# A change to a kernel

A Trainium2 kernel in Tile for eight cores. Each change is traced through the code before it is run; then its result is given, and at the end why.

## The inputs

From the reference program:

~~~python
D_MODEL = 1024
BATCH = 1
SEQ = 128
DEPTH = 1
DEC_BATCH = 1
DEC_SEQ = 512
PAST_LEN = 128
GRID_W = 64
N_FOUR_GROUPS = 4
FOUR_GROUP = 128
FOUR_W = N_FOUR_GROUPS * FOUR_GROUP
N_HEADS = 4
HEAD_K = 128
HEAD_V = 128
HGRN_K_W = N_HEADS * HEAD_K
HGRN_V_W = N_HEADS * HEAD_V
D_FF = 2816
CHUNK = 32
N_MOD = 9
EPS = 1e-6
IN_COLS = FOUR_W + 3 * HGRN_K_W + 2 * HGRN_V_W + 2 * D_MODEL
kernel_name = "hybrid_fnet_hgrn2_macaron_diffusion_step"
_drawn_inputs = setup_float32
def setup_float32(seed: int = 0) -> dict:
    key = jax.random.key(0)
    ks = jax.random.split(key, 17)
    n = jax.random.normal
    f32 = jnp.float32
    return {
        "x_prompt": n(ks[0], (BATCH, SEQ, D_MODEL), f32),
        "x_sample": n(ks[1], (DEC_BATCH, DEC_SEQ, D_MODEL), f32),
        "state_hgrn": 0.5 * n(ks[2], (DEC_BATCH, DEPTH, 2, N_HEADS, HEAD_K, HEAD_V), f32),
        "c": n(ks[3], (DEC_BATCH, D_MODEL), f32),
        "c_ctx": n(ks[4], (D_MODEL,), f32),
        "w_mod": 0.5 * D_MODEL ** -0.5 * n(ks[5], (DEPTH, D_MODEL, N_MOD * D_MODEL), f32),
        "b_mod": 0.01 * n(ks[6], (DEPTH, N_MOD * D_MODEL), f32),
        "norm_pre": 1.0 + 0.05 * n(ks[7], (DEPTH, 3, D_MODEL), f32),
        "norm_post": 1.0 + 0.05 * n(ks[8], (DEPTH, 3, D_MODEL), f32),
        "ffn_w_in": D_MODEL ** -0.5 * n(ks[9], (DEPTH, 2, D_MODEL, 2 * D_FF), f32),
        "ffn_w_out": D_FF ** -0.5 * n(ks[10], (DEPTH, 2, D_FF, D_MODEL), f32),
        "w_in": D_MODEL ** -0.5 * n(ks[11], (DEPTH, D_MODEL, IN_COLS), f32),
        "w_four": FOUR_W ** -0.5 * n(ks[12], (DEPTH, FOUR_W, D_MODEL), f32),
        "hgrn_gain": 1.0 + 0.05 * n(ks[13], (DEPTH, HGRN_V_W), f32),
        "w_hgrn": HGRN_V_W ** -0.5 * n(ks[14], (DEPTH, HGRN_V_W, D_MODEL), f32),
        "w_out": D_MODEL ** -0.5 * n(ks[15], (DEPTH, D_MODEL, D_MODEL), f32),
        "lb_logits": 0.5 * n(ks[16], (DEPTH + 1, 2, HGRN_K_W), f32),
    }
def setup_float32(seed=0):
    import zlib
    import numpy as np
    out = dict(_drawn_inputs(seed))
    spreads = {}
    factors = {'state_hgrn': 8.0, 'norm_post': 3.451, 'hgrn_gain': 6.248}
    for name, (base, spread) in spreads.items():
        noise = np.random.default_rng([zlib.crc32(name.encode()), seed]).standard_normal(out[name].shape)
        drawn = base * np.exp(spread * noise) if base else spread * noise
        out[name] = __import__('jax').numpy.asarray(drawn.astype(out[name].dtype))
    for name, factor in factors.items():
        out[name] = (out[name] * factor).astype(out[name].dtype)
    return out
def setup_inputs():
    return {k: jnp.asarray(v).astype(jnp.bfloat16) for k, v in setup_float32(0).items()}
~~~

## The kernel

This version passes the check below. Parts that the changes do not touch are left out, as marked.

~~~python
import numpy as np
import concourse.bass as bass
from concourse import mybir
AF = mybir.ActivationFunctionType
ALU = mybir.AluOpType
BF = mybir.dt.bfloat16
F32 = mybir.dt.float32
I32 = mybir.dt.int32
GROUPS = [list(range(8))]
D = 1024
KT = 8
FF = 352
HT = [(0, 128), (128, 128), (256, 96)]
EPS = 1e-6
LEVELS = (64, 32, 16)
SHARE = {
    "W1": "W0", "hT30": "hT10", "hT31": "hT11", "ttok0": "hT10", "ttok1": "hT11", "wo2": "wmB", "wh": "wlg",
    "rcv0_01": "rcv0", "rcv1_01": "rcv1", "rcv0_11": "rcv2", "rcv1_11": "rcv3",
    "rcv0_02": "rcv0", "rcv1_02": "rcv1", "rcv0_12": "rcv2", "rcv1_12": "rcv3", "ya0": "wmB", "ya1": "W0",
    "th": "x00", "lf": "x01", "cc_": "x10", "ct": "x11", "dg0": "x02", "dg1": "x12", "gsnd": "snd0",
    "Dl0": "junk", "Dl1": "junk2", "Dl2": "xo", "ma0": "G1", "mb0": "A2", "ma1": "B2", "sall": "wq", "yr": "k2", "orc": "kf",
    "wmA": "am", "yo0": "xo", "yo1": "wz", "b30x": "b10x", "b31x": "b11x", "osnd": "Eq", "ysnd": "uT",
}
BLK = (0, 1, 3, 4)
def input_shard_spec():
    allax = ("core_a", "core_b", "hbm")
    return {
        "ffn_w_out": (None, None, allax, None),
        "state_hgrn": (None, None, "hbm", ("core_a", "core_b"), None, None),
        "lb_logits": (None, "hbm", ("core_a", "core_b")),
    }
def _tables():
    w = np.arange(512)
    r, c = w // 64, w % 64
    th = 2 * np.pi * ((np.outer(r, r) % 8) / 8.0 + (np.outer(c, c) % 64) / 64.0)
    cl, sl = np.cos(th) / 16, np.sin(th) / 16
    n = np.arange(128)
    thp = 2 * np.pi * (np.outer(n, n) % 128) / 128.0
# ... lines 39 to 42 left out
    for h in range(2):
        half = slice(64 * h, 64 * h + 64)
        ch[h, :, 64 * h:64 * h + 64] = cp[:, half] / 16
        ch[h, :, 128 + 64 * h:192 + 64 * h] = -sp[:, half] / 16
    masks = np.zeros((2, 128, 4, 128))
    s, t = np.meshgrid(np.arange(128), np.arange(128), indexing="ij")
    for li, L in enumerate(LEVELS):
# ... lines 50 to 59 left out
BLK = (0, 1, 3, 4)
class Plan:
    def __init__(self):
        self.ev, self.tasks, self.pe, self.dve, self.n = {}, [], 0.0, 0.0, 0
        self.fill = None
    def spawn(self, gen, bias=0.0, at=0.0):
        self.n += 1
        t = {"g": gen, "ready": at, "bias": bias, "n": self.n, "want": None}
        self.tasks.append(t)
        self._next(t)
    def _next(self, t):
        try:
            w = next(t["g"])
            t["want"] = w if isinstance(w, str) else tuple(w) + (0, 0, 0, True)[len(w):]
        except StopIteration:
            self.tasks.remove(t)
    def done(self, name, lat=0.0):
        self.ev[name] = self.now + lat
    def run(self):
        while self.tasks:
# ... lines 80 to 100 left out
            else:
# ... lines 102 to 107 left out
                if dve:
                    self.dve = max(self.dve, end + (0.2 if pe else 0) if wait else st) + dve
                    if wait:
                        end = max(end, self.dve)
# ... lines 112 to 114 left out
def kernel(tc, ins, outs):
    with tc.manual_schedule():
        _kernel(tc, ins, outs)
def _kernel(tc, ins, outs):
# ... lines 119 to 122 left out
    d_tok = nc.inline_tensor(bf(tok), "t_tok")
# ... lines 124 to 131 left out
    V, A_, P_, T_ = nc.vector, nc.scalar, nc.gpsimd, nc.tensor
    plan = Plan()
# ... lines 134 to 136 left out
    with pool as sb, psb as pb, psd as pd:
        cnt = [0]
        def S(shape, dt=BF, name=None, tag=None, bufs=None):
            cnt[0] += 1
            nm = name or f"t{cnt[0]}"
            kw = {}
            if bufs is not None:
                kw["bufs"] = bufs
            return sb.tile(shape, dt, name=nm, tag=tag or SHARE.get(nm, nm), **kw)
        def big(dt=F32):
            cnt[0] += 1
            return pb.tile([128, 512 if dt == F32 else 1024], dt, name=f"big{cnt[0]}", tag="big")
        def mm(o, l, r, st, sp):
            T_.matmul(o, lhsT=l, rhs=r, start=st, stop=sp)
        def flat(t):
            return t[:].rearrange("p a b -> p (a b)")
        cspecs, copen, K = [], {}, {}
        def coll(name, shapes):
            cspecs.append((name, shapes))
        def cadvance():
            if not cspecs:
                copen.clear()
                return
            name, shapes = cspecs.pop(0)
            tiles = [S(sh, dt, nm) for sh, dt, nm in shapes]
            cm = tc.collective(replica_groups=GROUPS, shared_outs=[t[:] for t in tiles], sems=len(tiles))
            cc = cm.__enter__()
            copen.update(name=name, cm=cm, cc=cc, tiles=tiles, i=0)
        def csend(name, src, pat, gather):
            assert copen["name"] == name, (copen["name"], name)
            i, cc, tl = copen["i"], copen["cc"], copen["tiles"]
            kw = {"repeat" if gather else "rearrange": pat}
            inc = cc.remote_dma_broadcast_einops(tl[i][:], src, remote_sem=cc.sems[i], **kw)
            cc.wait_inc(cc.sems[i], inc, acquire=[tl[i][:]])
            copen["i"] += 1
            if copen["i"] == len(tl):
                copen["cm"].__exit__(None, None, None)
                cadvance()
            return tl[i]
        coll("mA", [([128, 8, 4], F32, "mAe")])
        for b in range(2):
            coll(f"f1{b}", [([128, 8, 4, 40], BF, f"rcv{i}_{b}1") for i in range(2)])
            if b == 0:
                coll("mB", [([128, 8, 14], F32, "mBe")])
        for b in range(2):
            coll(f"h2{b}", [([128, 8, KT, 40], BF, f"hT2{b}")])
        coll("gab", [([128, 8, 2, 80], BF, "grc")])
        coll("y", [([128, 8, 80], BF, "yr")])
        coll("o", [([128, 8, 80], BF, "orc")])
        for b in range(2):
            coll(f"h3{b}", [([128, 8, KT, 40], BF, f"hT3{b}")])
        for b in range(2):
            coll(f"f2{b}", [([128, 8, 4, 40], BF, f"rcv{i}_{b}2") for i in range(2)])
            if b == 0:
                coll("kv", [([128, 8, 128], BF, "sall")])
        for b in range(2):
            coll(f"out{b}", [([40, 8, D], BF, f"ya{b}")])
        cadvance()
        onesd = S([128, 128], BF, "onesd")
        V.memset(onesd[:], 0.5 / D)
        warm = pd.tile([128, 512], F32, name="warm", tag="warm")
        def fill(n):
            for _ in range(n):
                mm(warm[:, 0:128], onesd[:], onesd[:], True, True)
        plan.fill = fill
        ld = nc.sync.dma_start
# ... lines 203 to 226 left out
        def load_ffn(i, split, mid=lambda: None):
            src = ins["ffn_w_in"][0, i].rearrange("(k p) c -> p k c", p=128)
            W = K.pop("W2t") if i else S([128, 2 * KT * FF + 3 * D], BF, f"W{i}")
# ... lines 230 to 233 left out
            def inp(j):
                ld(wg[:, n * j:n * j + n, :], src[:, n * j:n * j + n, bass.ds(pid * FF, FF)])
                ld(wu[:, n * j:n * j + n, :], src[:, n * j:n * j + n, bass.ds(pid * FF + 2816, FF)])
            inp(0)
            def rest():
                for j in range(1, split):
                    inp(j)
                mid()
                ld(wo[:, 0:2, :], ins["ffn_w_out"][0, i, 0:256, :].rearrange("(t p) c -> p t c", p=128))
                ld(wo[0:96, 2, :], ins["ffn_w_out"][0, i, 256:352, :])
            return (wg, wu, wo), rest
        def mid():
            for t in range(3):
                ld(xs[1, t][0][:], xs[1, t][1])
        W1, w1rest = load_ffn(0, 2, mid)
        def gate(t):
            P_.memset(t[0:1, 0, 0:1], 0.0)
        onesh = S([128, 128], BF, "onesh")
# ... lines 252 to 272 left out
        def newton(u, n, nm, rows=128):
            y, a, h = (S([rows, n], F32, nm + c) for c in "yah")
            V.tensor_scalar(y[:].bitcast(I32), u.bitcast(I32), -0.5, float(0x5F3759DF - 0x400000), ALU.mult, ALU.add)
            V.tensor_tensor(a[:], y[:], y[:], op=ALU.mult)
            V.tensor_tensor(a[:], a[:], u, op=ALU.mult)
            V.scalar_tensor_tensor(out=h[:], in0=a[:], scalar=1.5, in1=a[:], op0=ALU.subtract, op1=ALU.mult)
            V.scalar_tensor_tensor(out=y[:], in0=a[:], scalar=1.5, in1=y[:], op0=ALU.subtract, op1=ALU.mult)
            V.scalar_tensor_tensor(out=h[:], in0=a[:], scalar=1.5, in1=h[:], op0=ALU.subtract, op1=ALU.mult)
            V.scalar_tensor_tensor(out=y[:], in0=h[:], scalar=1.5, in1=y[:], op0=ALU.subtract, op1=ALU.mult)
            return y
# ... lines 283 to 287 left out
        A_.activation(cond[:, :, 0], pB[:, 8:16], AF.Silu)
        def mods(p, w, i):
            for k in range(KT):
                mm(p[:, 2 * i:2 * i + 2], w[:, k, 128 * i:128 * i + 128], cond[:, k, :], k == 0, k == KT - 1)
        def mods_send(p, nt, nm):
            own = S([128, nt * 2], F32, nm + "o")
            V.tensor_copy(own[:], p[:, 0:2 * nt])
            return csend(nm, own[:], "R p f -> S p R f", True)
        def mods2(ev, nt, base, nm):
            md = S([128, 8 * nt, 2], F32, nm + "m")
            V.tensor_tensor(md[:], ev[:].rearrange("p r (i t) -> p (r i) t", t=2),
                            prm[:, base:base + 8 * nt].unsqueeze(2).to_broadcast([128, 8 * nt, 2]), op=ALU.add)
            return md
        junk = S([128, D], BF, "junk")
        junk2 = S([128, D], BF, "junk2")
        def sumsq(b, t):
            x_, n = xs[b, t][0], 128 if t < 2 else 64
            if t == 1:
                V.scalar_tensor_tensor(out=junk2[0:n, :], in0=x_[:], scalar=1.0, in1=x_[:], op0=ALU.mult,
                                       op1=ALU.mult, accum_out=ssb[b][0:n, t:t + 1])
            else:
                A_.activation(junk[0:n, :], x_[:], AF.Square, accum_out=ssb[b][0:n, t:t + 1])
        def scale_x(b):
            u = S([128, 3], F32, f"su{b}")
            V.tensor_scalar(u[:], ssb[b][:], 0.5 / D, 0.5 * EPS, ALU.mult, ALU.add)
            r = newton(u[:], 3, f"rn{b}")
            for t in range(3):
                x_, n = xs[b, t][0], 128 if t < 2 else 64
                V.tensor_scalar(x_[:], x_[:], r[0:n, t:t + 1], None, ALU.mult)
        sumsq(0, 0)
        pmA = big()
        fill(12)
        mods(pmA, wmA, 0)
        mods(pmA, wmA, 1)
        evA = mods_send(pmA, 2, "mA")
        P_.memset(W1[0][0:1, 4, 0:1], 0.0)
        w1rest()
        xo = S([80, D], BF, "xo")
        for b in range(2):
            ld(xo[40 * b:40 * b + 32, :], ins["x_sample"][0, bass.ds(pid * 32 + 256 * b, 32), :])
            ld(xo[40 * b + 32:40 * b + 40, :], ins["x_prompt"][0, bass.ds(pid * 8 + 64 * b, 8), :])
        wmB = S([128, KT, 896], BF, "wmB")
        for j in range(2):
            ld(wmB[:, 4 * j:4 * j + 4, :], wm[:, 4 * j:4 * j + 4, bass.ds(pid * 896 + 2048, 896)])
        dirt = S([128, 5], F32, "dirt")
        ld(dirt[:], d_dir[bass.ds(dr, 1), :, :].rearrange("a p c -> p (a c)"))
        wi = ins["w_in"][0].rearrange("(k p) c -> p k c", p=128)
        wz, wq, wv, wu_ = (S([128, KT, 128], BF, n_) for n_ in ("wz", "wq", "wv", "wu_"))
        wgab = S([128, KT, 256], BF, "wgab")
        maskt = S([128, 4, 128], BF, "maskt")
        st0 = S([128, 128], BF, "st0")
        tch = S([128, 256], BF, "tch")
        ttokp = S([128, 256], BF, "ttokp")
        wlg = S([128, KT, 512], BF, "wlg")
        ttok = [S([128, 2, 1024], BF, f"ttok{i}") for i in range(2)]
        wo2 = S([128, KT, D], BF, "wo2")
        wh = S([128, 4, D], BF, "wh")
        wf = S([128, 4, D], BF, "wf")
        sumsq(0, 1)
        sumsq(0, 2)
        fill(20)
        pA = big(BF)
        T_.transpose(pA[:, 0:126], rowsA[:, :], ident[0:126, 0:126])
        prm = S([128, 126], F32, "prm")
# ... lines 352 to 355 left out
        KORD = ((0, 0), (1, 0), (0, 1), (1, 1), (0, 2), (1, 2), (2, 0), (2, 1))
        def x_transposes(b, ks, pt, t):
            x_, n = xs[b, t][0], 128 if t < 2 else 64
            for j, k in enumerate(ks):
                T_.transpose(pt[:, 320 * j + 128 * t:320 * j + 128 * t + n], x_[:, 128 * k:128 * k + 128], ident[0:n, 0:n])
        def x_evac(b, k, pt, j):
            h = hT1[b]
            for ty, o, i_ in ((1, h[:, k, :, 0:32], pt[:, 320 * j:320 * j + 256].rearrange("p (a b) -> p a b", a=8)),
                              (0, h[:, k, :, 32:40], pt[:, 320 * j + 256:320 * j + 320].rearrange("p (a b) -> p a b", a=8))):
                if k not in K3[1]:
                    V.tensor_scalar(o, i_, a1[:, k, ty:ty + 1], sh1[:, k, ty:ty + 1], ALU.mult, ALU.add)
                else:
                    A_.activation(o, i_, AF.Identity, scale=a1[:, k, ty:ty + 1], bias=sh1[:, k, ty:ty + 1])
        fill(12)
        pts = [big(BF) for _ in K3]
        for t in range(3):
            for ks_, pt in zip(K3, pts):
# ... lines 373 to 375 left out
        def pre_coef(sc, i, nm):
            a = S([128, KT, 2], F32, nm)
            V.scalar_tensor_tensor(out=a[:], in0=sc, scalar=1.0,
                                   in1=prm[:, 72 + 8 * i:80 + 8 * i].unsqueeze(2).to_broadcast([128, KT, 2]),
                                   op0=ALU.add, op1=ALU.mult)
            return a
        a1 = pre_coef(sc1, 0, "a1")
        def h1cols(b):
            return lambda k: hT1[b][:, k, :, :].rearrange("p a b -> p (a b)")
        def ffn_task(nm, b, mv, W, first=None, wait=None):
# ... lines 386 to 389 left out
            def flush():
                while pend:
                    pend.pop(0)()
            def silu(pg, m):
                sg = S([128, 320], BF, tag="sg", bufs=2)
                A_.activation(sg[0:m, :], pg[0:m, 0:320], AF.Silu)
                return sg
            def gate_up(pu, sg, t, m):
                hd = S([128, 320], BF, tag=f"hid{t}", bufs=2)
                V.tensor_tensor(hd[0:m, :], pu[0:m, 0:320], sg[0:m, :], op=ALU.mult)
                hid.append(hd)
            for t, (c0, m) in enumerate(HT):
                if first and t < 2:
                    pg, pu = first[2 * t], first[2 * t + 1]
                    sg = silu(pg, m)
                else:
                    pg, pu = big(), big()
                    for w, p in ((wg, pg), (wu, pu)):
                        yield (1.31, 0, 0.4 if pend else 0, False)
                        flush()
                        for k in range(KT):
                            mm(p[0:m, 0:320], w[:, k, c0:c0 + m], mv(k), k == 0, k == KT - 1)
                        if w is wg:
                            sg = silu(pg, m)
                pend.append(lambda pu=pu, sg=sg, t=t, m=m: gate_up(pu, sg, t, m))
            for i in range(2):
                snd = S([128, 8, 4, 40], BF, tag=f"snd{i}")
                for kk in range(4):
                    k = 4 * i + kk
                    yield (0.49, 0, 0.4 if b == 0 and k % 2 == 1 or k == 0 else 0, False)
                    flush()
                    po = big()
                    for t, (c0, m) in enumerate(HT):
                        mm(po[:, 0:320], wo[0:m, t, 128 * k:128 * k + 128], hid[t][0:m, :], t == 0, t == 2)
                    e = (snd[:, :, kk, :], po[:, 0:320].rearrange("p (a b) -> p a b", a=8))
                    pend.append((lambda e=e: V.tensor_copy(*e)) if b == 0 and k % 2 == 0 else (lambda e=e: A_.copy(*e)))
                yield (0, 0)
                flush()
                if nm == "f2" and b == 0 and i == 0:
                    yield "h3s1"
                rcvs[nm, b, i] = csend(f"{nm}{b}", snd[:], "R p S a f -> S p R a f", False)
                plan.done(f"{nm}{b}{i}", 2.6 if i == 0 else 2.8)
                if b == 1 and i == 1:
                    plan.done(nm + "s")
                if nm == "f1" and b == 0 and i == 1:
                    gate(wz)
                    ld(wz[:], wi[:, :, bass.ds(head * 128 + dr * 512 + 1024, 128)])
                    ld(wq[:], wi[:, :, bass.ds(head * 128 + 512, 128)])
                    ld(wv[:], wi[:, :, bass.ds(head * 128 + 2048, 128)])
                    ld(flat(maskt), d_mask[bass.ds(dr, 1), :, :].rearrange("a p c -> p (a c)"))
                    ld(st0[:], ins["state_hgrn"][0, 0, 0, 0])
        rcvs = {}
        def add_pieces(nm, b, p, i):
            r_ = rcvs[nm, b, i]
            for R in range(8):
                mm(p[:, 0:160], ident[:], r_[:, R, :, :].rearrange("p a f -> p (a f)"), R == 0, R == 7)
        def meansq(sq, n, w, on):
            pn = big()
            mm(pn[:, 0:w], eps1[:], one1[0:1, 0:w], True, False)
            mm(pn[:, 0:w], eps2[:], one1[0:1, 0:w], False, False)
            for k in range(n):
                mm(pn[:, 0:w], on[:], sq[:, k, :] if n > 1 else sq, False, k == n - 1)
            return pn
        def residual(p_fn, parts, x, G, nm, out):
# ... lines 454 to 456 left out
            for i in range(parts):
                p = big()
                yield from p_fn(p, i)
                yield (0, 0, 0.3)
# ... lines 461 to 488 left out
        for n_, (q, j) in enumerate(KORD):
            k = K3[q][j]
            x_evac(0, k, pts[q], j)
            for t in range(2):
                c0, m = HT[t]
                for w, p in zip(W1[:2], accA[2 * t:2 * t + 2]):
                    mm(p[0:m, 0:320], w[:, k, c0:c0 + m], h1cols(0)(k), n_ == 0, n_ == KT - 1)
        xT = S([128, KT, 80], F32, "xT")
        def mod(m):
            return K["mB"][:, 8 * (m - 2):8 * (m - 1), :]
        def expand(c, nm):
            e = S([128, KT, 40], F32, nm)
            P_.tensor_copy(e[:, :, 0:32], c[:, :, 1:2].to_broadcast([128, KT, 32]))
            P_.tensor_copy(e[:, :, 32:40], c[:, :, 0:1].to_broadcast([128, KT, 8]))
            K[nm] = e
        def post_coef(g, i, f, nm):
            a = S([128, KT, 2], F32, nm)
            V.scalar_tensor_tensor(out=a[:], in0=g, scalar=f,
                                   in1=prm[:, 96 + 8 * i:104 + 8 * i].unsqueeze(2).to_broadcast([128, KT, 2]),
                                   op0=ALU.mult, op1=ALU.mult)
            return a
        dd, omd, sgn, nsgn, ndd = (dirt[:, i:i + 1] for i in range(5))
        hgain = S([128, 4], F32, "hgain")
        hl = S([128, 3], F32, "hl")
        for t in range(3):
            sumsq(1, t)
        scale_x(1)
        def second_x_task():
            yield (0, 2.8)
            for n_, ks_ in enumerate(K3):
                yield (0.55, 0)
                pt = big(BF)
                for t in range(3):
                    x_transposes(1, ks_, pt, t)
                yield (0, 0.2, 0 if n_ == 1 else 0.54 * len(ks_), False)
                for j, k in enumerate(ks_):
                    x_evac(1, k, pt, j)
            plan.done("h1B", 1.0)
        def modsB_task():
            yield "f101"
            yield (0, -2.9)
            p = big()
            for i in range(7):
                yield (0.2, 0)
                mods(p, wmB, i)
            ev = mods_send(p, 7, "mB")
            yield (0.35, 0)
            px = big(BF)
            for k in range(KT):
                T_.transpose(px[:, 80 * k:80 * k + 80], xo[:, 128 * k:128 * k + 128], ident[0:80, 0:80])
            V.tensor_copy(flat(xT), px[:, 0:640])
            V.tensor_scalar(hgain[:], prm[:, 120:124], 0.5, None, ALU.mult)
            lbd = S([128, 1], F32, "lbd")
            V.tensor_tensor(lbd[:], prm[:, 124:125], prm[:, 125:126], op=ALU.subtract)
            A_.activation(lbd[:], lbd[:], AF.Tanh, scale=0.5)
            V.tensor_scalar(hl[:, 0:1], lbd[:], -0.25, 0.25, ALU.mult, ALU.add)
            V.tensor_scalar(hl[:, 1:2], lbd[:], 0.25, 0.75, ALU.mult, ALU.add)
            V.tensor_scalar(hl[:, 2:3], lbd[:], 0.25, -0.25, ALU.mult, ALU.add)
            yield (0, 1.5)
            K["mB"] = mods2(ev, 7, 16, "mB")
            expand(post_coef(mod(2), 0, 0.5, "g1c"), "G1")
            expand(pre_coef(mod(4), 1, "a2c"), "A2")
            expand(mod(3), "B2")
            plan.done("mB", 1.5)
            yield (0, 4.0)
            expand(post_coef(mod(5), 1, 1.0, "g2c"), "G2")
            expand(pre_coef(mod(7), 2, "a3c"), "A3")
            yield (0, 4.0)
            expand(mod(6), "B3")
            expand(post_coef(mod(8), 2, 0.5, "g3c"), "G3")
        x1, h2, hT2 = [None, None], [None, None], [None, None]
        def pieces_fn(nm, b):
            def f(p, i):
                yield f"{nm}{b}{i}"
                yield (0.65, 0.2)
                add_pieces(nm, b, p, i)
            return f
        def bound1(b):
            o = [None]
            yield f"f1{b}1"
            yield "mB"
            yield from residual(pieces_fn("f1", b), 2, xT[:, :, 40 * b:40 * b + 40], K["G1"], f"b1{b}", o)
            x1[b] = o[0]
            yield from prenorm(x1[b], K["A2"], K["B2"], f"b1{b}p", o)
            h2[b] = o[0]
            if b == 0:
                yield "f1s"
            yield (0, 0)
            hT2[b] = csend(f"h2{b}", h2[b][:], "R p a f -> S p R a f", True)
            plan.done(f"h2{b}", 3.0)
            yield (0, 0.2)
            if b == 0:
                gate(wu_)
                ld(wu_[:], wi[:, :, bass.ds(head * 128, 128)])
                ld(wgab[:], wi[:, :, bass.ds(pid * 256 + 3072, 256)])
                ld(tch[:], d_ch[bass.ds(dr, 1), :, :].rearrange("a p c -> p (a c)"))
                ld(ttokp[:], d_tokp[:, :])
                ld(wlg[:], wi[:, :, 2560:3072])
            else:
                gate(ttok[0])
                for i in range(2):
                    ld(ttok[i][:], d_tok[256 * i:256 * i + 256, :].rearrange("(t p) c -> p t c", p=128))
                ld(wf[:], ins["w_four"][0].rearrange("(k p) c -> p k c", p=128))
                ld(wh[:], ins["w_hgrn"][0].rearrange("(k p) c -> p k c", p=128))
                for i in range(4):
                    ld(wo2[:, 2 * i:2 * i + 2, :], ins["w_out"][0].rearrange("(k p) c -> p k c", p=128)[:, 2 * i:2 * i + 2, :])
        th = S([128, 640], F32, "th")
        lf = S([128, 640], F32, "lf")
        qs = S([128, 640], BF, "qs")
        tq = S([128, 640], BF, "tq")
        ks = S([128, 640], BF, "ks")
        vT = S([128, 640], BF, "vT")
        uT = S([128, 640], BF, "uT")
        cc_ = S([128, 640], F32, "cc_")
        ct = S([128, 640], F32, "ct")
        vv = S([128, 640], BF, "vv")
        gsnd = S([128, 8, 2, 80], BF, "gsnd")
        def proj(w, b):
            p = big()
            h = hT2[b]
            s0, p0 = (0, 256) if b == 0 else (64, 0)
            for k in range(KT):
                mm(p[:, s0:s0 + 256], w[:, k, :], h[:, :, k, 0:32], k == 0, k == KT - 1)
            for k in range(KT):
                mm(p[:, p0:p0 + 64], w[:, k, :], h[:, :, k, 32:40], k == 0, k == KT - 1)
            return p
        def inproj_task(b):
            yield f"h2{b}"
            c = slice(320 * b, 320 * b + 320)
            yield (1.35, 0)
            p = proj(wz, b)
            A_.activation(th[:, c], p[:, 0:320], AF.Tanh, scale=0.5)
            P_.tensor_scalar(ks[:, c], th[:, c], hl[:, 2:3], hl[:, 0:1], ALU.mult, ALU.add)
            if b == 1:
                A_.activation(lf[:, c], th[:, c], AF.Ln, scale=hl[:, 0:1], bias=hl[:, 1:2])
                plan.done(f"lf{b}", 1.9)
            yield (1.35, 0)
            p = proj(wq, b)
            A_.activation(tq[:, c], p[:, 0:320], AF.Tanh, scale=0.5)
            if b == 0:
                A_.activation(lf[:, c], th[:, c], AF.Ln, scale=hl[:, 0:1], bias=hl[:, 1:2])
            if b == 0:
                plan.done(f"lf{b}", 1.9)
            yield (0, 0.5 if b == 0 else 1.0)
            yield (0, 0, 0.4, False)
            V.scalar_tensor_tensor(out=qs[:, c], in0=tq[:, c], scalar=1.0, in1=p[:, 0:320], op0=ALU.add, op1=ALU.mult)
            yield (1.35, 0)
            p = proj(wv, b)
            A_.copy(vT[:, c], p[:, 0:320])
            plan.done(f"v{b}", 0.5)
        def extra_task(b):
            yield f"v{b}"
            c = slice(320 * b, 320 * b + 320)
            yield (1.35, 0)
            p = proj(wu_, b)
            A_.copy(uT[:, c], p[:, 0:320])
            plan.done(f"u{b}", 0.5)
            for i in range(2):
                yield (1.25, 0)
                p = big()
                for k in range(KT):
                    mm(p[:, 0:320], wgab[:, k, 128 * i:128 * i + 128], hT2[b][:, :, k, :], k == 0, k == KT - 1)
                tg = S([128, 320], F32, tag="tgab", bufs=2)
                A_.activation(tg[:], p[:, 0:320], AF.Tanh, scale=0.5)
                P_.tensor_scalar(gsnd[:, :, i, 40 * b:40 * b + 40], tg[:].rearrange("p (a b) -> p a b", a=8), 0.5, 0.5, ALU.mult, ALU.add)
            if b == 1:
                yield (0, 1.0)
                K["grc"] = csend("gab", gsnd[:], "R p S a f -> S p R a f", False)
                plan.done("gab", 2.5)
        def blk(t, b, lo=0, hi=640):
            return t[:, lo:hi].rearrange("p (n b) -> p n b", b=b)
        dce = S([128, 5], F32, "dce")
        dcm = S([128, 5], F32, "dcm")
        Eq = S([128, 640], BF, "Eq")
        Ek = S([128, 640], BF, "Ek")
        q2 = S([128, 640], BF, "q2")
        k2 = S([128, 640], BF, "k2")
        kf = S([128, 640], BF, "kf")
        kb = S([128, 640], BF, "kb")
        Aa = S([128, 4, 640], BF, "am")
        dec = S([128, 5], F32, "dec")
        GR = ((0, 256), (256, 640))
        def hgrn_task(g):
            lo, hi = GR[g]
            w = hi - lo
            nb = w // 128
            b0 = lo // 128
            c = slice(lo, hi)
            def bk(t, b):
                return t[:, 0:w].rearrange("p (n b) -> p n b", b=b)
            f = w / 256
            yield f"lf{g}"
            yield (0, 0.1, 1.0 * f)
            V.tensor_tensor_scan(cc_[:, c], amask[:, c], lf[:, c], 0.0, ALU.mult, ALU.add)
            V.scalar_tensor_tensor(out=ct[:, c], in0=lf[:, c], scalar=ndd, in1=cc_[:, c], op0=ALU.mult, op1=ALU.add)
            Dl, El = [None] * 4, [None] * 4
            def level_sub(li):
                Dl[li] = S([128, 384], F32, tag=SHARE.get(f"Dl{li}", f"Dl{li}"))
                if li < 3:
                    L = LEVELS[li]
                    ref = blk(cc_, 2 * L, lo, hi)[:, :, L - 1:L].to_broadcast([128, w // (2 * L), 2 * L])
                    eng = P_ if li < 2 else V
                    eng.tensor_tensor(bk(Dl[li], 2 * L), blk(ct, 2 * L, lo, hi), ref, op=ALU.subtract)
                else:
                    ref = blk(cc_, 16, lo, hi)[:, :, 7:8].to_broadcast([128, w // 16, 16])
                    V.tensor_tensor(bk(Dl[li], 16), blk(ct, 16, lo, hi), ref, op=ALU.subtract)
                    V.tensor_scalar(Dl[li][:, 0:w], Dl[li][:, 0:w], 40.0, -40.0, ALU.min, ALU.max)
            def level_exp(li):
                E = S([128, 384], BF, tag="El", bufs=2)
                E2 = E
                if li < 3:
                    L = LEVELS[li]
                    A_.activation(bk(E, 2 * L)[:, :, 0:L], bk(Dl[li], 2 * L)[:, :, 0:L], AF.Exp, scale=-1.0)
                    A_.activation(bk(E, 2 * L)[:, :, L:], bk(Dl[li], 2 * L)[:, :, L:], AF.Exp)
                else:
                    A_.activation(E[:, 0:w], Dl[li][:, 0:w], AF.Exp, scale=sgn)
                    E2 = S([128, 384], BF, "El2")
                    A_.activation(E2[:, 0:w], Dl[li][:, 0:w], AF.Exp, scale=nsgn)
                El[li] = (E, E2)
            def level_mul(li):
                E, E2 = El[li]
                X = S([128, 384], BF, tag="Xl", bufs=2)
                Y = S([128, 384], BF, tag="Yl", bufs=2)
                V.tensor_tensor(X[:, 0:w], qs[:, c], E[:, 0:w], op=ALU.mult)
                V.tensor_tensor(Y[:, 0:w], ks[:, c], E2[:, 0:w], op=ALU.mult)
                return X, Y
            def level_mm(li, X, Y):
                pa = big()
                for n in range(nb):
                    mm(pa[:, 128 * n:128 * n + 128], Y[:, 128 * n:128 * n + 128], X[:, 128 * n:128 * n + 128], True, True)
                return pa
            def level_mask(li, pa):
                V.tensor_tensor(blk(Aa[:, li, :], 128, lo, hi), pa[:, 0:w].rearrange("p (n b) -> p n b", b=128),
                                maskt[:, li:li + 1, :].to_broadcast([128, nb, 128]), op=ALU.mult)
            level_sub(0)
            level_sub(1)
            yield (0, 0, 0.15)
            V.tensor_scalar(dce[:, b0:b0 + nb], blk(cc_, 128, lo, hi)[:, :, 127], dd, None, ALU.mult)
            V.tensor_scalar(dcm[:, b0:b0 + nb], blk(cc_, 128, lo, hi)[:, :, 127], omd, None, ALU.mult)
            for n in range(b0, b0 + nb):
                cb = slice(128 * n, 128 * n + 128)
                A_.activation(Ek[:, cb], ct[:, cb], AF.Exp, scale=nsgn, bias=dcm[:, n:n + 1])
                A_.activation(Eq[:, cb], ct[:, cb], AF.Exp, scale=sgn, bias=dce[:, n:n + 1])
            A_.activation(dec[:, b0:b0 + nb], blk(cc_, 128, lo, hi)[:, :, 127], AF.Exp)
            yield (0, 0, 0.34 * f, False)
            level_sub(2)
            yield f"v{g}"
            yield (0.2, 0)
            pvt = big(BF)
            for n in range(nb):
                T_.transpose(pvt[:, 128 * n:128 * n + 128], vT[:, lo + 128 * n:lo + 128 * n + 128], ident[:])
            yield (0, 0, 0.6 * f)
            level_sub(3)
            yield (0, 0.1, 0.42 * f)
            V.tensor_tensor(k2[:, c], ks[:, c], Ek[:, c], op=ALU.mult)
            V.tensor_tensor(q2[:, c], qs[:, c], Eq[:, c], op=ALU.mult)
            level_exp(0)
            A_.copy(vv[:, c], pvt[:, 0:w])
            yield (0.2, 0.1)
            pk = big(BF)
            for n in range(nb):
                T_.transpose(pk[:, 128 * n:128 * n + 128], k2[:, lo + 128 * n:lo + 128 * n + 128], ident[:])
            level_exp(1)
            A_.activation(kf[:, c], pk[:, 0:w], AF.Copy, scale=omd)
            A_.activation(kb[:, c], pk[:, 0:w], AF.Copy, scale=dd)
            if g == 1:
                V.tensor_copy(kf[:, 256:384], pk[:, 0:128])
            plan.done(f"kf{g}", 0.9)
            yield (0, 0.1, 0.42 * f)
            xy = level_mul(0)
# ... lines 759 to 770 left out
            level_mask(3, pa)
            plan.done(f"lv{g}", 0.2)
        def cols(t, n):
            return t[:, 128 * BLK[n]:128 * BLK[n] + 128]
        gg = {}
        def g_task(b):
            yield "v1"
            yield (0.9, 0)
            p = big()
            for i in range(4):
                for k in range(KT):
                    mm(p[:, 40 * i:40 * i + 40], wlg[:, k, 128 * i:128 * i + 128], h2[b][:, k, :], k == 0, k == KT - 1)
            g_ = S([128, 160], F32, f"gg{b}")
            tg = S([128, 160], F32, f"tg{b}")
            A_.activation(tg[:], p[:, 0:160], AF.Tanh, scale=0.5)
            yield (0, 0.4)
            V.scalar_tensor_tensor(out=g_[:], in0=tg[:], scalar=1.0, in1=p[:, 0:160], op0=ALU.add, op1=ALU.mult)
            P_.tensor_tensor(g_[:].rearrange("p (a b) -> p a b", a=4), g_[:].rearrange("p (a b) -> p a b", a=4),
                             hgain[:].unsqueeze(2).to_broadcast([128, 4, 40]), op=ALU.mult)
            gg[b] = g_
        def state_task():
            yield "kf0"
            yield "kf1"
            yield (0.5, 0)
            pkv = big()
            for j in range(3):
                mm(pkv[:, 128 * j:128 * j + 128], cols(kf, j), cols(vv, j), True, False)
                mm(pkv[:, 128 * j:128 * j + 128], cols(kb, 3 - j), cols(vv, 3 - j), False, True)
            mm(pkv[:, 384:512], kf[:, 256:384], vv[:, 256:384], True, True)
            yield (0, 0.1, 0.4)
            dA = S([128, 5], F32, "dA")
            dB = S([128, 5], F32, "dB")
            V.tensor_scalar(dA[:], dec[:], omd, None, ALU.mult)
            V.tensor_scalar(dB[:], dec[:], dd, None, ALU.mult)
            for j in range(3):
                V.tensor_tensor(dA[:, BLK[j]:BLK[j] + 1], dA[:, BLK[j]:BLK[j] + 1], dB[:, BLK[3 - j]:BLK[3 - j] + 1], op=ALU.add)
            SA = S([128, 4, 128], BF, "SA")
            SB = S([128, 4, 128], BF, "SB")
# ... lines 809 to 822 left out
        def kv_task():
            yield "f201"
            yield (0, -2.0)
            sall = csend("kv", K["sfin"][:], "R p f -> S p R f", True)
            plan.done("kvs", 0.0)
            yield (0, 3.0)
            for d_ in range(2):
                ld(outs[2][0, 0, d_].rearrange("h k v -> k h v"), sall[:, d_::2, :])
        def o_task():
# ... lines 832 to 853 left out
            yield (0, 0.3)
            K["orc"] = csend("o", osnd[:].rearrange("p s b f -> p s (b f)"), "R p S f -> S p R f", False)
            K["W2t"] = S([128, 2 * KT * FF + 3 * D], BF, "W1")
            P_.memset(K["W2t"][0:1, 0:1], 0.0)
            K["W2"], w2rest = load_ffn(1, 2)
            w2rest()
            plan.done("o", 2.0)
        def four_task():
            yield "u0"
            yield "u1"
            PQ = S([128, 5, 256], BF, "PQ")
            for n0, n1 in ((0, 2), (2, 4), (4, 5)):
                yield (0.25, 0)
                pp = big()
                for n in range(n0, n1):
                    mm(pp[:, 256 * (n - n0):256 * (n - n0) + 256], uT[:, 128 * n:128 * n + 128], tch[:], True, True)
                A_.copy(PQ[:, n0:n1, :].rearrange("p a b -> p (a b)"), pp[:, 0:256 * (n1 - n0)])
            yield (0, 1.5)
            py, pyp = big(), big()
            yield (1.0, 0)
            for n in range(4):
                q_ = PQ[:, BLK[n], :]
                mm(py[:, 0:512], q_[:, 0:128], ttok[n // 2][:, n % 2, 0:512], n == 0, False)
                mm(py[:, 0:512], q_[:, 128:256], ttok[n // 2][:, n % 2, 512:1024], False, n == 3)
                if n == 1:
                    yield (1.2, 0)
            mm(pyp[:, 0:128], PQ[:, 2, 0:128], ttokp[:, 0:128], True, False)
            mm(pyp[:, 0:128], PQ[:, 2, 128:256], ttokp[:, 128:256], False, True)
            yield (0, 0)
            ysnd = S([128, 8, 2, 40], BF, "ysnd")
            A_.copy(ysnd[:, :, :, 0:32].rearrange("p s b f -> p b s f"), py[:, 0:512].rearrange("p (b s f) -> p b s f", b=2, s=8))
            A_.copy(ysnd[:, :, :, 32:40].rearrange("p s b f -> p b s f"), pyp[:, 0:128].rearrange("p (b s f) -> p b s f", b=2, s=8))
            yield "gab"
            yield (0, -2.0)
            K["yr"] = csend("y", ysnd[:].rearrange("p s b f -> p s (b f)"), "R p S f -> S p R f", False)
            plan.done("ys", 0.0)
            yield (0, 2.0)
            plan.done("y", 0)
        x2, hT3 = [None, None], [None, None]
        ma = {}
        def fl(ap):
            return ap.rearrange("p r i f -> p (r i) f")
        def v40(p):
            return p[:, 0:320].rearrange("p (a b) -> p a b", b=40)
        def brancha_task(b):
            yield "y"
            yield "gab"
            p = big()
            for k in range(KT):
                if k % 2 == 0:
# ... lines 904 to 960 left out
            def p_fn(p, i):
                yield (0.85, 0.2)
                for kk in range(4):
                    k = 4 * i + kk
                    for r in range(KT):
                        mm(p[:, 40 * kk:40 * kk + 40], wo2[:, r, 128 * k:128 * k + 128], mg_[:, r, :], r == 0, r == KT - 1)
# ... lines 967 to 976 left out
        def ffn2_task(b):
            yield f"h3{b}"
            yield from ffn_task("f2", b, lambda k: hT3[b][:, :, k, :], K["W2"])
# ... lines 980 to 999 left out
        plan.spawn(second_x_task(), bias=1.4)
        plan.spawn(modsB_task(), bias=0.2)
        plan.spawn(bound1(0), bias=0.5)
        plan.spawn(ffn_task("f1", 1, h1cols(1), W1, wait="h1B"), bias=0.2)
        plan.spawn(bound1(1), bias=1.2)
        plan.spawn(inproj_task(0), bias=0.1)
        plan.spawn(hgrn_task(0), bias=0.7)
        plan.spawn(inproj_task(1), bias=0.5)
        plan.spawn(hgrn_task(1), bias=0.6)
        plan.spawn(state_task(), bias=0.4)
# ... lines 1010 to 1013 left out
        plan.spawn(four_task(), bias=0.1)
        plan.spawn(kv_task())
        plan.spawn(o_task(), bias=0.5)
        for b in range(2):
            plan.spawn(brancha_task(b))
        plan.spawn(front_task(), bias=0.6)
# ... lines 1020 to 1027 left out
~~~

## The check

Each version is built for the chip and then run in the instruction-level simulator with its race detector on. The run must end, and the outputs must be finite and agree with the reference within bounds. A version can fail by a data race, a semaphore race, a deadlock, NaN or inf, wrong values, a read of memory that it has not written, or a refusal by the build. The simulator fills memory that was never written with NaN and refuses most reads of bytes that still belong to an earlier tile. Tile gives a tile its slot at its first write; tiles of one tag take their slots in the order in which the code first writes them, while other ready work may be reordered; a deadlock over slots is found when the kernel is built. The race detector takes semaphore waits and drains, with what follows from them, as order. Queue order serves between TensorE's matmuls and transposes, except in the row-tile case below; on another engine it does not order a compute instruction's write after an earlier compute instruction's read, whatever the distance. It also counts as data races, when nothing orders them, two engines on one PSUM bank and 32-partition quadrant, reads included; two matmuls from different row tiles of one tiling mode into one bank and quadrant; and two Pool instructions in which different Q7 cores both read or both write the same 16 partitions, the cores being counted from each operand's start partition. A wait on an engine's compute instruction covers its earlier compute instructions. Most reads of SBUF or PSUM bytes last written under another tensor's name are refused, padding included.

## Change 1, to the kernel above

~~~diff
--- before.py
+++ after.py
@@ -14,10 +14,10 @@
 EPS = 1e-6
 LEVELS = (64, 32, 16)
 SHARE = {
-    "W1": "W0", "hT30": "hT10", "hT31": "hT11", "ttok0": "hT10", "ttok1": "hT11", "wo2": "wmB", "wh": "wlg",
+    "W1": "W0", "hT30": "hT10", "hT31": "hT11", "Wm": "W0", "wo2": "wmB",
     "rcv0_01": "rcv0", "rcv1_01": "rcv1", "rcv0_11": "rcv2", "rcv1_11": "rcv3",
     "rcv0_02": "rcv0", "rcv1_02": "rcv1", "rcv0_12": "rcv2", "rcv1_12": "rcv3", "ya0": "wmB", "ya1": "W0",
-    "th": "x00", "lf": "x01", "cc_": "x10", "ct": "x11", "dg0": "x02", "dg1": "x12", "gsnd": "snd0",
+    "th": "x00", "lf": "x01", "cc_": "x10", "ct": "x11", "dg0": "x02", "dg1": "x12", "gsnd": "snd0", "eq": "hT10", "ek": "hT11",
     "Dl0": "junk", "Dl1": "junk2", "Dl2": "xo", "ma0": "G1", "mb0": "A2", "ma1": "B2", "sall": "wq", "yr": "k2", "orc": "kf",
     "wmA": "am", "yo0": "xo", "yo1": "wz", "b30x": "b10x", "b31x": "b11x", "osnd": "Eq", "ysnd": "uT",
 }
@@ -174,10 +174,9 @@
                 cadvance()
             return tl[i]
         coll("mA", [([128, 8, 4], F32, "mAe")])
+        coll("mB", [([128, 8, 14], F32, "mBe")])
         for b in range(2):
             coll(f"f1{b}", [([128, 8, 4, 40], BF, f"rcv{i}_{b}1") for i in range(2)])
-            if b == 0:
-                coll("mB", [([128, 8, 14], F32, "mBe")])
         for b in range(2):
             coll(f"h2{b}", [([128, 8, KT, 40], BF, f"hT2{b}")])
         coll("gab", [([128, 8, 2, 80], BF, "grc")])
@@ -338,8 +337,6 @@
         st0 = S([128, 128], BF, "st0")
         tch = S([128, 256], BF, "tch")
         ttokp = S([128, 256], BF, "ttokp")
-        wlg = S([128, KT, 512], BF, "wlg")
-        ttok = [S([128, 2, 1024], BF, f"ttok{i}") for i in range(2)]
         wo2 = S([128, KT, D], BF, "wo2")
         wh = S([128, 4, D], BF, "wh")
         wf = S([128, 4, D], BF, "wf")
@@ -427,6 +424,8 @@
                 flush()
                 if nm == "f2" and b == 0 and i == 0:
                     yield "h3s1"
+                if nm == "f1" and b == 0 and i == 0:
+                    yield "mBs"
                 rcvs[nm, b, i] = csend(f"{nm}{b}", snd[:], "R p S a f -> S p R a f", False)
                 plan.done(f"{nm}{b}{i}", 2.6 if i == 0 else 2.8)
                 if b == 1 and i == 1:
@@ -520,18 +519,22 @@
                 pt = big(BF)
                 for t in range(3):
                     x_transposes(1, ks_, pt, t)
-                yield (0, 0.2, 0 if n_ == 1 else 0.54 * len(ks_), False)
+                yield (0, 0.1)
                 for j, k in enumerate(ks_):
+                    yield (0, 0, 0 if n_ == 1 else 0.54, False)
                     x_evac(1, k, pt, j)
             plan.done("h1B", 1.0)
         def modsB_task():
+            yield (0, 4.6)
+            p = big()
+            yield (1.0, 0.1)
+            for i in range(7):
+                mods(p, wmB, i)
+            yield (0, 0, 0.1)
+            ev = mods_send(p, 7, "mB")
+            plan.done("mBs")
             yield "f101"
             yield (0, -2.9)
-            p = big()
-            for i in range(7):
-                yield (0.2, 0)
-                mods(p, wmB, i)
-            ev = mods_send(p, 7, "mB")
             yield (0.35, 0)
             px = big(BF)
             for k in range(KT):
@@ -544,7 +547,7 @@
             V.tensor_scalar(hl[:, 0:1], lbd[:], -0.25, 0.25, ALU.mult, ALU.add)
             V.tensor_scalar(hl[:, 1:2], lbd[:], 0.25, 0.75, ALU.mult, ALU.add)
             V.tensor_scalar(hl[:, 2:3], lbd[:], 0.25, -0.25, ALU.mult, ALU.add)
-            yield (0, 1.5)
+            yield (0, 0.3)
             K["mB"] = mods2(ev, 7, 16, "mB")
             expand(post_coef(mod(2), 0, 0.5, "g1c"), "G1")
             expand(pre_coef(mod(4), 1, "a2c"), "A2")
@@ -579,15 +582,18 @@
             yield (0, 0.2)
             if b == 0:
                 gate(wu_)
+                Wm = S([128, 2 * KT * FF + 3 * D], BF, "Wm")
+                K["wlg"] = Wm[:, 0:4096].rearrange("p (k c) -> p k c", k=KT)
+                K["ttok"] = [Wm[:, 4096 + 2048 * i:6144 + 2048 * i].rearrange("p (t c) -> p t c", t=2) for i in range(2)]
                 ld(wu_[:], wi[:, :, bass.ds(head * 128, 128)])
                 ld(wgab[:], wi[:, :, bass.ds(pid * 256 + 3072, 256)])
                 ld(tch[:], d_ch[bass.ds(dr, 1), :, :].rearrange("a p c -> p (a c)"))
                 ld(ttokp[:], d_tokp[:, :])
-                ld(wlg[:], wi[:, :, 2560:3072])
             else:
-                gate(ttok[0])
+                gate(K["wlg"])
+                ld(K["wlg"], wi[:, :, 2560:3072])
                 for i in range(2):
-                    ld(ttok[i][:], d_tok[256 * i:256 * i + 256, :].rearrange("(t p) c -> p t c", p=128))
+                    ld(K["ttok"][i], d_tok[256 * i:256 * i + 256, :].rearrange("(t p) c -> p t c", p=128))
                 ld(wf[:], ins["w_four"][0].rearrange("(k p) c -> p k c", p=128))
                 ld(wh[:], ins["w_hgrn"][0].rearrange("(k p) c -> p k c", p=128))
                 for i in range(4):
@@ -612,13 +618,19 @@
             for k in range(KT):
                 mm(p[:, p0:p0 + 64], w[:, k, :], h[:, :, k, 32:40], k == 0, k == KT - 1)
             return p
+        def qs_task(b, p):
+            yield (0, 0.4 if b == 0 else 0.4)
+            yield (0, 0, 0.4, False)
+            c = slice(320 * b, 320 * b + 320)
+            V.scalar_tensor_tensor(out=qs[:, c], in0=tq[:, c], scalar=1.0, in1=p[:, 0:320], op0=ALU.add, op1=ALU.mult)
+            plan.done(f"qs{b}")
         def inproj_task(b):
             yield f"h2{b}"
             c = slice(320 * b, 320 * b + 320)
             yield (1.35, 0)
             p = proj(wz, b)
             A_.activation(th[:, c], p[:, 0:320], AF.Tanh, scale=0.5)
-            P_.tensor_scalar(ks[:, c], th[:, c], hl[:, 2:3], hl[:, 0:1], ALU.mult, ALU.add)
+            (V if b == 0 else P_).tensor_scalar(ks[:, c], th[:, c], hl[:, 2:3], hl[:, 0:1], ALU.mult, ALU.add)
             if b == 1:
                 A_.activation(lf[:, c], th[:, c], AF.Ln, scale=hl[:, 0:1], bias=hl[:, 1:2])
                 plan.done(f"lf{b}", 1.9)
@@ -627,17 +639,15 @@
             A_.activation(tq[:, c], p[:, 0:320], AF.Tanh, scale=0.5)
             if b == 0:
                 A_.activation(lf[:, c], th[:, c], AF.Ln, scale=hl[:, 0:1], bias=hl[:, 1:2])
-            if b == 0:
                 plan.done(f"lf{b}", 1.9)
-            yield (0, 0.5 if b == 0 else 1.0)
-            yield (0, 0, 0.4, False)
-            V.scalar_tensor_tensor(out=qs[:, c], in0=tq[:, c], scalar=1.0, in1=p[:, 0:320], op0=ALU.add, op1=ALU.mult)
+            plan.spawn(qs_task(b, p), at=plan.now)
             yield (1.35, 0)
             p = proj(wv, b)
             A_.copy(vT[:, c], p[:, 0:320])
             plan.done(f"v{b}", 0.5)
+            plan.done(f"vp{b}")
         def extra_task(b):
-            yield f"v{b}"
+            yield f"vp{b}"
             c = slice(320 * b, 320 * b + 320)
             yield (1.35, 0)
             p = proj(wu_, b)
@@ -666,6 +676,8 @@
         kf = S([128, 640], BF, "kf")
         kb = S([128, 640], BF, "kb")
         Aa = S([128, 4, 640], BF, "am")
+        eq = S([128, 640], F32, "eq")
+        ek = S([128, 640], F32, "ek")
         dec = S([128, 5], F32, "dec")
         GR = ((0, 256), (256, 640))
         def hgrn_task(g):
@@ -687,7 +699,7 @@
                 if li < 3:
                     L = LEVELS[li]
                     ref = blk(cc_, 2 * L, lo, hi)[:, :, L - 1:L].to_broadcast([128, w // (2 * L), 2 * L])
-                    eng = P_ if li < 2 else V
+                    eng = P_ if li < 2 and g == 1 else V
                     eng.tensor_tensor(bk(Dl[li], 2 * L), blk(ct, 2 * L, lo, hi), ref, op=ALU.subtract)
                 else:
                     ref = blk(cc_, 16, lo, hi)[:, :, 7:8].to_broadcast([128, w // 16, 16])
@@ -722,16 +734,20 @@
                                 maskt[:, li:li + 1, :].to_broadcast([128, nb, 128]), op=ALU.mult)
             level_sub(0)
             level_sub(1)
-            yield (0, 0, 0.15)
-            V.tensor_scalar(dce[:, b0:b0 + nb], blk(cc_, 128, lo, hi)[:, :, 127], dd, None, ALU.mult)
-            V.tensor_scalar(dcm[:, b0:b0 + nb], blk(cc_, 128, lo, hi)[:, :, 127], omd, None, ALU.mult)
-            for n in range(b0, b0 + nb):
-                cb = slice(128 * n, 128 * n + 128)
-                A_.activation(Ek[:, cb], ct[:, cb], AF.Exp, scale=nsgn, bias=dcm[:, n:n + 1])
-                A_.activation(Eq[:, cb], ct[:, cb], AF.Exp, scale=sgn, bias=dce[:, n:n + 1])
-            A_.activation(dec[:, b0:b0 + nb], blk(cc_, 128, lo, hi)[:, :, 127], AF.Exp)
+            yield (0, 0, 0.9 * f)
+            nbb = lambda t: blk(t, 128, lo, hi)
+            V.tensor_scalar(dce[:, b0:b0 + nb], nbb(cc_)[:, :, 127], dd, None, ALU.mult)
+            V.tensor_scalar(dcm[:, b0:b0 + nb], nbb(cc_)[:, :, 127], omd, None, ALU.mult)
+            V.scalar_tensor_tensor(out=nbb(eq), in0=nbb(ct), scalar=sgn,
+                                   in1=dce[:, b0:b0 + nb].unsqueeze(2).to_broadcast([128, nb, 128]), op0=ALU.mult, op1=ALU.add)
+            V.scalar_tensor_tensor(out=nbb(ek), in0=nbb(ct), scalar=nsgn,
+                                   in1=dcm[:, b0:b0 + nb].unsqueeze(2).to_broadcast([128, nb, 128]), op0=ALU.mult, op1=ALU.add)
+            A_.activation(dec[:, b0:b0 + nb], nbb(cc_)[:, :, 127], AF.Exp)
+            A_.activation(Ek[:, c], ek[:, c], AF.Exp)
+            A_.activation(Eq[:, c], eq[:, c], AF.Exp)
             yield (0, 0, 0.34 * f, False)
             level_sub(2)
+            yield f"qs{g}"
             yield f"v{g}"
             yield (0.2, 0)
             pvt = big(BF)
@@ -779,7 +795,7 @@
             p = big()
             for i in range(4):
                 for k in range(KT):
-                    mm(p[:, 40 * i:40 * i + 40], wlg[:, k, 128 * i:128 * i + 128], h2[b][:, k, :], k == 0, k == KT - 1)
+                    mm(p[:, 40 * i:40 * i + 40], K["wlg"][:, k, 128 * i:128 * i + 128], h2[b][:, k, :], k == 0, k == KT - 1)
             g_ = S([128, 160], F32, f"gg{b}")
             tg = S([128, 160], F32, f"tg{b}")
             A_.activation(tg[:], p[:, 0:160], AF.Tanh, scale=0.5)
@@ -873,8 +889,8 @@
             yield (1.0, 0)
             for n in range(4):
                 q_ = PQ[:, BLK[n], :]
-                mm(py[:, 0:512], q_[:, 0:128], ttok[n // 2][:, n % 2, 0:512], n == 0, False)
-                mm(py[:, 0:512], q_[:, 128:256], ttok[n // 2][:, n % 2, 512:1024], False, n == 3)
+                mm(py[:, 0:512], q_[:, 0:128], K["ttok"][n // 2][:, n % 2, 0:512], n == 0, False)
+                mm(py[:, 0:512], q_[:, 128:256], K["ttok"][n // 2][:, n % 2, 512:1024], False, n == 3)
                 if n == 1:
                     yield (1.2, 0)
             mm(pyp[:, 0:128], PQ[:, 2, 0:128], ttokp[:, 0:128], True, False)
~~~

### Trace

1. Hunks in order.
 - SHARE: `ttok0`/`ttok1`/`wh` entries go; `Wm`→tag W0, `eq`→hT10, `ek`→hT11.
 - The mB collective moves from after f10 to after mA.
 - Tiles `wlg`, `ttok` go; they become views of `Wm`.
 - `ffn_task` gains `yield "mBs"` before the first f1 send.
 - `second_x_task` yields per k.
 - `modsB_task` sends mB early.
 - `bound1` creates `Wm`, and its b=1 pass loads wlg and ttok.
 - `qs_task` is split from `inproj_task`, which gains a `vp` event; `ks` for b=0 moves to Vector.
 - `hgrn_task`: subs 0 and 1 of g=0 move to Vector; the Ek/Eq exponents go through `eq`/`ek`; waits on `qs{g}` are added.
 - `g_task` and `four_task` read the views.

2. Space. `wlg` was 8·512·2 = 8192 B and held its tag with `wh` (4·1024·2 = 8192 B). Tag wlg goes and tag wh appears at the same size. `Wm` is 2·8·352+3·1024 = 8704 columns, identical to W0's tile. `eq`/`ek` are 640·4 = 2560 B in tags that hold 8·8·40·2 = 5120 B. Growth is zero.

3. Do the `Wm` views fit and cover the reads? wlg takes columns 0–4095 (8×512). ttok 0 takes 4096–6143 and ttok 1 takes 6144–8191, each 2×1024. All lie below 8704. `ld(K["wlg"], wi[:, :, 2560:3072])` writes 8×512, and each ttok load writes 2×1024 from 256 rows. Columns 8192–8703 are never written or read. Everything read is written under the name Wm.

4. Can `Wm` overwrite W0 while f1 still uses it? `Wm` is created in `bound1(0)`, but its first write is `gate(K["wlg"])` in `bound1(1)`. That pass follows `yield f"f1{b}1"` with b=1, so every f1 matmul is already emitted and is an accessor that the slot waits for. The memset at [0,0,0] overlaps the wlg load, so that load waits for Pool. The ttok loads come later on the same sync queue and are issued only after that wait.

5. Next tile in tag W0: `K["W2t"]`, first written in `o_task` after `csend("o", ...)`. The assert in `csend` forces y to be sent first, and `ysnd` is copied from `py`/`pyp` after the last ttok matmul. The wlg readers sit in `g_task`. Where `gg` is used is left out. Still, `g_task`'s matmuls need only h2, wlg and a PSUM slot, none of which comes from W2t, so no circle is printed. `ya1` comes last in the tag, as before.

6. Are the views loaded in code before they are read? `bound1(1)` marks `h21` with latency 3.0 and emits its loads after `yield (0, 0.2)`. `g_task` waits for `v1`, which needs three projections after h21; `four_task` waits for `u1`, later still. By the planned times the loads come first. The scheduler body of `run` is partly left out.

7. Tag hT10: hT10, eq, hT30; tag hT11: hT11, ek, hT31. `eq` and `ek` are first written in `hgrn_task(0)`, after `lf0`, hence after h20. `bound1(0)` sends h20 only after `yield "f1s"`, which is marked at b=1, i=1. All readers of both hT1 tiles are therefore emitted and do not depend on `eq`. hT30 opens after f1, h2, gab, y and o; o is the attention output, which needs the hgrn results. No slot cycle appears.

8. Collective order, by hand: mA's send opens mB; mB's send opens f10, whose two sends open f11, then h20. The first f1 send of b=0 waits for `mBs`, which `modsB_task` marks right after `mods_send(p, 7, "mB")`. Before that, `modsB_task` has only time yields, so no circle. Could b=1 of f1 send ahead of b=0 and trip the assert? Half 0 has two of its three tiles already accumulated: about 2·1.31+4·0.49 = 4.6 µs to its first send. mB is due near 4.6+1.0 µs. Half 1 waits for `h1B` and then has six 1.31 µs blocks and four of 0.49, so it stays behind.

9. mB reads `wmB` and `cond`: the wmB loads are emitted before the tasks start, so an earlier matmul simply waits for the DMA. `ev` is held until `mods2`, still after the send. `mod(m)` is used after `K["mB"]` is set.

10. `qs_task`: could `qs` be read before it is written? `q2` and `level_mul` follow `yield f"qs{g}"`, and `qs{b}` is marked after the write. Group 1 spans columns 256–640 and so also needs columns 256–319 from b=0. `qs_task(0)` is due about 0.4 µs after the b=0 wq projection, while qs1 lies behind h21 and two further projections. The projection's PSUM bank now stays open across proj(wv), but its reader needs only Vector and `tq`. The buffer count is left out.

11. Exponents. Old: `exp(sgn*ct + dce)` per block. New: `eq = ct*sgn + dce` with `dce` broadcast over 128 columns per block, then Exp. For g=0, nb=2, b0=0; for g=1, nb=3, b0=2. Indices match, and `ek` pairs `nsgn` with `dcm`. Operands are fp32 SBUF at partition 0, with a [P,1] scalar, which the Trainium skill allows on VectorE. Column range `c` is fully written before the Exp reads it. The skill says that DRAIN does not make a same-engine read-after-write safe (VectorE page); the dce→eq edge gets its semaphore from Tile.

12. Engine moves: `ks` with two [P,1] fp32 scalars is legal on Vector, and the subs have SBUF inputs starting at partition 0, so no quadrant mismatch. Could Dl0's reuse between groups circle? Group 1 writes tag junk after lf1, and group 0's `level_exp(0)` needs qs0 and v0, both from the earlier half. In `second_x_task`, each `pt` is filled before its evacuations, and the extra yields only space them.

13. Weighing: no certain fault was found. The riskiest new access is the `Wm` view over W0's bytes, closed by `yield f"f1{b}1"` ahead of `gate(K["wlg"])`. The remaining doubt is planner order and PSUM slots in the lines left out. The forecast is a pass.

Verdict before the run: it passes the check (chance of passing: 81 in 100).

### Result

The version passed the check.

## Why change 1 passed

A near version read memory that it had not written, or went out of bounds:

~~~text
concourse.bass_interp.WorkerFailure: Worker process crashed during simulation: 1 (exit code 1), 2 (exit code 1), 3 (exit code 1), 4 (exit code 1), 5 (exit code 1), 6 (exit code 1), 7 (exit code 1), 8 (exit code 1)
Worker 1 raised RuntimeError: Attempt to read data for sbuf tensor qs_420 (id: 66) accessed memory that's uninitialized
(The other workers' errors are in this exception's `raised`, and on stderr.)
~~~

From that version to this one:

~~~diff
--- before.py
+++ after.py
@@ -624,4 +624,5 @@
             c = slice(320 * b, 320 * b + 320)
             V.scalar_tensor_tensor(out=qs[:, c], in0=tq[:, c], scalar=1.0, in1=p[:, 0:320], op0=ALU.add, op1=ALU.mult)
+            plan.done(f"qs{b}")
         def inproj_task(b):
             yield f"h2{b}"
@@ -747,4 +748,5 @@
             yield (0, 0, 0.34 * f, False)
             level_sub(2)
+            yield f"qs{g}"
             yield f"v{g}"
             yield (0.2, 0)
~~~

The easiest place to break is the move of the `qs` write out of `inproj_task`. Before, `inproj_task` issued `V.scalar_tensor_tensor(out=qs[:, c], ...)` ahead of the `wv` projection, so `yield f"v{g}"` in `hgrn_task` also meant that the half's `qs` write had been emitted. After `plan.spawn(qs_task(b, p), at=plan.now)` the write belongs to a separate task, and `plan.done(f"v{b}", 0.5)` says nothing about it.

The near version lacks `plan.done(f"qs{b}")` and `yield f"qs{g}"`. Its message names `qs_420` as uninitialized. The likely reader is `V.tensor_tensor(q2[:, c], qs[:, c], Eq[:, c], ...)`, the first printed use after `v{g}`; the message names no instruction. In this version the event is marked right after the write is emitted, and `hgrn_task` waits for it before that use and before `level_mul`.

The deciding rule, from the code and confirmed by the message: a read emitted before its write has no producer for Tile to wait on, so the plan must put the write first.

For group 1, columns 256 to 319 come from half 0, while the task waits only for `qs1`. Those columns rest on `qs_task(0)` having run earlier, which planned time supports and the passing run bears out.

On a chip. No chip run of this version is shown, and a pass in the simulator leaves that open.

The trace in hindsight. The forecast was right. Step 10 decided it: it asked whether `qs` could be read before it is written and closed that with `yield f"qs{g}"`, the very line the near version lacks. Step 13 named the `Wm` view as the riskiest access; the near run shows the `qs` hand-off breaking. Steps 6 and 8 and the group 1 part of step 10 rested on planned times whose scheduler is partly left out; steps 5 and 10 also left the use of `gg` and the PSUM buffer count open. The pass settles these doubts for this version, at the build and in the simulator.

To carry over. When a write is moved out of a task into one spawned separately, check each reader that relied on the old task's later event, and find the event that now stands between the moved write and the first read.
